# A change to a kernel

A Trainium2 kernel in Tile. Each change is traced through the code before it is run; then its result is given, and at the end why.

## The inputs

From the reference program:

~~~python
D_MODEL = 1024
BATCH = 1
SEQ = 512
DEPTH = 1
HEAD_DIM = 64
N_BRANCHES = 4
BRANCH_WIDTH = 256
RWKV_HEADS = 4
RWKV_WIDTH = RWKV_HEADS * HEAD_DIM
RWKV_DECAY_RANK = 64
RWKV_ICL_RANK = 64
RWKV_GATE_RANK = 128
RWKV_DECAY_SCALE = 0.606531
RWKV_LN_EPS = 64e-5
RWKV_COLS = 3 * RWKV_WIDTH + RWKV_DECAY_RANK + RWKV_ICL_RANK + RWKV_GATE_RANK
DIL_PATTERNS = ((128, 1), (512, 4), (2048, 16))
DIL_GROUPS = 3
DIL_HEADS_PER_GROUP = 4
DIL_HEADS = DIL_GROUPS * DIL_HEADS_PER_GROUP
DIL_QKV = DIL_HEADS * HEAD_DIM
DIL_COLS = 3 * DIL_QKV
DIFF_HEADS = 4
DIFF_QK_DIM = 32
DIFF_V_DIM = 2 * DIFF_QK_DIM
DIFF_Q_COLS = DIFF_HEADS * 2 * DIFF_QK_DIM
DIFF_V_COLS = DIFF_HEADS * DIFF_V_DIM
DIFF_COLS = 2 * DIFF_Q_COLS + DIFF_V_COLS
DIFF_QBLOCK = 128
DIFF_SUBLN_EPS = 1e-5
CONV_CHANNELS = 256
CONV_WIDTH = 31
CONV_COLS = 2 * CONV_CHANNELS
CONV_LN_EPS = 1e-5
GATE_COLS = N_BRANCHES * D_MODEL
IN_COLS = RWKV_COLS + DIL_COLS + DIFF_COLS + CONV_COLS + GATE_COLS
~~~

## The kernel

This version passes the check below. Parts that the changes do not touch are left out, as marked.

~~~python
import math
from contextlib import ExitStack
import numpy as np
import concourse.bass as bass
import concourse.tile as tile
from concourse import mybir
from concourse.masks import make_identity
F32 = mybir.dt.float32
F32R = mybir.dt.float32r
AF = mybir.ActivationFunctionType
ALU = mybir.AluOpType
AX = mybir.AxisListType
PSUM = bass.MemoryType.PSUM
DRAM = bass.MemoryType.DRAM
S, D, NT, KD = 512, 1024, 4, 8
RT = 6
# ... lines 17 to 22 stand in the diff
BIG = 1e30
VEC = [("gate_bias", 32), ("mu", 8), ("w0", 2), ("a0", 2), ("k_k", 2), ("k_a", 2), ("r_k", 2),
       ("mix_pre", 8), ("ffn_pre", 8), ("dw_b", 2), ("cln_g", 2), ("cln_b", 2), ("dw", 62)]
VOFF, _o = {}, 0
# ... lines 27 to 29 left out
NVEC = _o
# ... lines 31 to 43 left out
PIECES = {}
_W = [0]
# ... lines 46 to 84 left out
def kern(tc, A, dbg=None):
    nc = tc.nc
    W = A["wblk"]
    with ExitStack() as ctx:
        cp = ctx.enter_context(tc.tile_pool(name="const", bufs=1))
        wp = ctx.enter_context(tc.tile_pool(name="wts", bufs=2))
        hp_ = ctx.enter_context(tc.tile_pool(name="hT", bufs=1))
        ident = cp.tile([128, 128], F32, name="ident")
        make_identity(nc, ident)
        vec = cp.tile([128, NVEC], F32, name="vec")
        half_neg = cp.tile([128, 16], F32, name="half_neg")
# ... lines 96 to 98 left out
        def row_bc(pool, name, eng):
            w = dict(ROWS)[name]
            t = pool.tile([128, w], F32, name=f"row_{name}")
            eng.dma_start(out=t, in_=A["rows"][0:1, ROFF[name]:ROFF[name] + w].partition_broadcast(128)
                          if False else A["rows"][0:1, ROFF[name]:ROFF[name] + w].to_broadcast([128, w]))
            return t
        early = {}
        def wload(name, offset=None):
            if name in early:
                return early.pop(name)
# ... lines 109 to 115 stand in the diff
                    s = slice(c * w // 2, (c + 1) * w // 2)
                    nc.scalar.copy(out=hi[:, s], in_=raw[:, s])
                    nc.vector.tensor_tensor(out=lo[:, s], in0=raw[:, s], in1=hi[:, s].bitcast(F32), op=ALU.subtract)
            return hi, lo
        def split_from(ps, hi, lo):
            with tc.high_priority(offset=PRI):
                nc.scalar.copy(out=hi, in_=ps)
                nc.vector.tensor_tensor(out=lo, in0=ps, in1=hi.bitcast(F32), op=ALU.subtract)
# ... lines 124 to 127 left out
        h_hi = hp_.tile([128, KD, S], F32R, name="h_hi", tag="h_hi")
        h_lo = hp_.tile([128, KD, S], F32R, name="h_lo", tag="h_lo")
        def cm_gemm(ps, name, hh=(h_hi, h_lo), halves=(slice(0, S),)):
# ... lines 131 to 136 left out
        HALF = (slice(0, 256), slice(256, 512))
        def tm_gemm(ps, name, hh=(h_hi, h_lo)):
            for i in range(2):
                w = wload(f"{name}_{i}")
                for t in range(NT):
                    tt = slice(t * 128, (t + 1) * 128)
                    for kk in range(4):
                        k = i * 4 + kk
# ... lines 145 to 173 stand in the diff
                        nc.tensor.transpose(out=p[:, i, tt * 128:(tt + 1) * 128], in_=xn[tt][:, (2 * q + i) * 128:(2 * q + i + 1) * 128], identity=ident)
                with tc.high_priority(offset=PRI):
                    for i in range(2):
                        k = 2 * q + i
                        nc.scalar.activation(out=hh[0][:, k, tk], in_=p[:, i, :], func=AF.Copy, scale=V(gain, k))
                        nc.vector.scalar_tensor_tensor(out=hh[1][:, k, tk], in0=p[:, i, :], scalar=V(gain, k), in1=hh[0][:, k, tk].bitcast(F32),
                                                       op0=ALU.mult, op1=ALU.subtract)
        with ExitStack() as mx:
            mp = mx.enter_context(tc.tile_pool(name="mix", bufs=1))
# ... lines 183 to 189 stand in the diff
                    return ps.tile(shape, F32, name=name, tag="o", bufs=3)
                merged = hp_.tile([128, KD, S], F32, name="merged", tag="merged")
                def y_tiles(n):
                    return (mp.tile([128, 2, S], F32R, name=f"y_hi{n}", tag=f"y_hi{n in (0, 1)}"),
                            mp.tile([128, 2, S], F32R, name=f"y_lo{n}", tag=f"y_lo{n in (0, 1)}"))
                with tc.tile_pool(name="start", bufs=1) as sp:
# ... lines 196 to 210 stand in the diff
                def gates(n, y):
                    yh, yl = y
                    for d in range(KD):
                        g = gps(f"g{n}{d}")
                        w = cm_gemm(g, f"gate{n}{d}")
                        th = mp.tile([128, S], F32, name=f"th{n}{d}", tag="th", bufs=2)
                        with tc.high_priority(offset=PRI):
                            nc.scalar.activation(out=th, in_=g, func=AF.Tanh, bias=hb[:, n * 8 + d:n * 8 + d + 1], scale=0.5)
                        p = gps(f"p{n}{d}")
                        for kk in range(2):
                            c = slice((8 + kk) * 128, (9 + kk) * 128)
                            mm3(p, (w[0][:, c], w[1][:, c]), (yh[:, kk, :], yl[:, kk, :]), kk == 0, kk == 1)
                        with tc.high_priority(offset=PRI):
                            if first[0]:
                                nc.vector.scalar_tensor_tensor(out=merged[:, d, :], in0=th, scalar=1.0, in1=p, op0=ALU.add, op1=ALU.mult)
                            else:
                                nc.vector.scalar_tensor_tensor(out=th, in0=th, scalar=1.0, in1=p, op0=ALU.add, op1=ALU.mult)
                                nc.vector.tensor_tensor(out=merged[:, d, :], in0=merged[:, d, :], in1=th, op=ALU.add)
                    first[0] = False
# ... lines 230 to 234 left out
            x1 = hp_.tile([128, NT, D], F32, name="x1", tag="merged")
            ps = ctx.enter_context(tc.tile_pool(name="ps2", bufs=1, space=PSUM, reuse_waits="tile"))
            with ExitStack() as ox:
                op = ox.enter_context(tc.tile_pool(name="outp", bufs=1, side="right", reuse_waits="tile"))
# ... lines 239 to 249 left out
                for hf in range(2):
                    for j in range(4):
# ... lines 252 to 261 left out
                        with tc.high_priority(offset=PRI):
                            cj = slice(j * 256, (j + 1) * 256)
                            for tt in range(2):
                                t = 2 * hf + tt
                                nc.vector.tensor_tensor(out=ot[:, t, cj], in0=p[:, tt, :], in1=gpost[:, cj], op=ALU.mult)
                                jk = op.tile([128, 256], F32, name=f"jk{j}{t}", tag="jk", bufs=2)
                                nc.scalar.activation(out=jk, in_=p[:, tt, :], func=AF.Square, accum_out=oss[:, t, j:j + 1])
                    with tc.high_priority(offset=PRI):
                        for t in (2 * hf, 2 * hf + 1):
                            s1 = op.tile([128, 1], F32, name=f"os1{t}", tag="os1", bufs=2)
# ... lines 272 to 278 stand in the diff
            fp = fx.enter_context(tc.tile_pool(name="ffn", bufs=1, reuse_waits="tile"))
            fh, fl = [None] * NFF, [None] * NFF
            def f_tiles(f):
                if fh[f] is None:
                    fh[f] = fp.tile([128, S], F32R, name=f"fh{f}")
                    fl[f] = fp.tile([128, S], F32R, name=f"fl{f}")
            def gate_up(f, ts_, name):
                n = ts_.stop - ts_.start
# ... lines 287 to 339 left out
def conv_gemm(E, pool):
    nc, gps = E["nc"], E["gps"]
    u = pool.tile([128, 2, 30 + S], F32, name="cv_u", tag="cv_u")
    nc.gpsimd.memset(u[:, :, 0:30], 0.0)
    for m in range(2):
        pb = gps(f"cvb{m}")
        E["cm_gemm"](pb, f"conv_b{m}", halves=E["HALF"] if m == 0 else (slice(0, S),))
        th = pool.tile([128, S], F32, name=f"cv_th{m}", tag="cv_t", bufs=2)
        nc.scalar.activation(out=th, in_=pb, func=AF.Tanh, scale=0.5)
        pa = gps(f"cva{m}")
        E["cm_gemm"](pa, f"conv_a{m}", halves=E["HALF"] if m == 0 else (slice(0, S),))
        nc.vector.scalar_tensor_tensor(out=u[:, m, 30:], in0=th, scalar=1.0, in1=pa, op0=ALU.add, op1=ALU.mult)
    return u
def conv_chain(E, pool, u):
    nc, V, ident, sps = E["nc"], E["V"], E["ident"], E["sps"]
    wh = pool.tile([128, 62], F32, name="cv_w")
    nc.vector.tensor_scalar(out=wh, in0=E["vec"][:, VOFF["dw"]:VOFF["dw"] + 62], scalar1=0.5, scalar2=0.0, op0=ALU.mult, op1=ALU.add)
    acc = pool.tile([128, 2, S], F32, name="cv_acc")
    for m in range(2):
        nc.vector.tensor_scalar(out=acc[:, m, :], in0=u[:, m, 0:S], scalar1=wh[:, m * 31:m * 31 + 1], scalar2=V("dw_b", m),
                                op0=ALU.mult, op1=ALU.add)
        for j in range(1, 31):
            nc.vector.scalar_tensor_tensor(out=acc[:, m, :], in0=u[:, m, j:j + S], scalar=wh[:, m * 31 + j:m * 31 + j + 1],
                                           in1=acc[:, m, :], op0=ALU.mult, op1=ALU.add)
    with E["tc"].high_priority(offset=PRI):
        return conv_tail(E, pool, acc)
def conv_tail(E, pool, acc):
    nc, V, ident, sps = E["nc"], E["V"], E["ident"], E["sps"]
# ... lines 368 to 375 left out
        nc.scalar.copy(out=yt[:, 2 * q:2 * q + 2, :], in_=p)
    st = pool.tile([128, NT, 6], F32, name="cv_st")
# ... lines 378 to 385 left out
    nc.vector.tensor_scalar(out=hg, in0=E["vec"][:, VOFF["cln_g"]:VOFF["cln_g"] + 4], scalar1=0.5, scalar2=0.0, op0=ALU.mult, op1=ALU.add)
    y = E["y_tiles"](3)
    for m in range(2):
        p = sps([128, S], f"cvq{m}")
        for t in range(NT):
            nc.tensor.transpose(out=p[:, t * 128:(t + 1) * 128], in_=yt[:, t, m * 128:(m + 1) * 128], identity=ident)
        z = pool.tile([128, S], F32, name=f"cv_z{m}", tag="cv_t", bufs=2)
        nc.scalar.activation(out=z, in_=p, func=AF.Identity, scale=V("cln_g", m), bias=V("cln_b", m))
        nc.scalar.activation(out=acc[:, m, :], in_=p, func=AF.Tanh, scale=hg[:, m:m + 1], bias=hg[:, 2 + m:3 + m])
# ... lines 395 to 411 stand in the diff
    with E["tc"].high_priority(offset=PRI):
        for q in range(2):
            nc.scalar.copy(out=v[:, 2 * q:2 * q + 2, :], in_=p[q])
# ... lines 415 to 423 stand in the diff
        nc.gpsimd.dma_start(out=bias, in_=E["A"]["diffb"])
    ls = pool.tile([128, 2], F32, name="df_ls")
    lj = pool.tile([128, 32], F32, name="df_lj")
    for i in range(2):
        nc.vector.tensor_tensor_reduce(out=lj, in0=lam[:, i * 64:i * 64 + 32], in1=lam[:, i * 64 + 32:i * 64 + 64], scale=1.0, scalar=0.0,
                                       op0=ALU.mult, op1=ALU.add, accum_out=ls[:, i:i + 1])
    nc.scalar.activation(out=ls, in_=ls, func=AF.Exp)
    nlam = pool.tile([128, 1], F32, name="df_nl")
# ... lines 432 to 437 stand in the diff
        o = ops([128, 4, 64], f"dfo{t}")
        den = pool.tile([128, 4, 2], F32, name=f"df_den{t}", tag="df_den", bufs=2)
# ... lines 440 to 449 stand in the diff
                                               op0=ALU.add, op1=ALU.min, accum_out=nm)
                nc.scalar.activation(out=xx[:, :n], in_=xx[:, :n], func=AF.Exp, scale=-1.0, bias=nm, accum_out=den[:, h, m:m + 1])
                P.append(xx)
            c = pool.tile([128, 1], F32, name=f"df_c{t}{h}", tag="df_c", bufs=2)
# ... lines 454 to 460 stand in the diff
            nc.scalar.copy(out=pT[:, :t + 1, :], in_=pt[:, :t + 1, :])
            for j in range(t + 1):
                nc.tensor.matmul(out=o[:, h, :], lhsT=pT[:, j, :], rhs=X["v"][:, j, h * 64:(h + 1) * 64], start=(j == 0), stop=(j == t))
        r0 = pool.tile([128, 4], F32, name=f"df_r0{t}", tag="df_r0", bufs=2)
        nc.vector.reciprocal(out=r0, in_=den[:, :, 0])
        oo = pool.tile([128, 4, 64], F32, name=f"df_oo{t}", tag="df_oo", bufs=2)
        nc.vector.tensor_tensor(out=oo, in0=o, in1=r0.unsqueeze(2).to_broadcast([128, 4, 64]), op=ALU.mult)
        sq = pool.tile([128, 4, 64], F32, name=f"df_sq{t}", tag="df_sq", bufs=2)
        nc.scalar.activation(out=sq, in_=oo, func=AF.Square)
        ss = pool.tile([128, 4], F32, name=f"df_ss{t}", tag="df_ss", bufs=2)
        nc.vector.tensor_reduce(out=ss, in_=sq, axis=AX.X, op=ALU.add)
        r = E["rstd_of"](pool, ss, 4, 1.0 / 64, 1e-5, f"df{t}")
        nc.vector.tensor_tensor(out=oo, in0=oo, in1=r.unsqueeze(2).to_broadcast([128, 4, 64]), op=ALU.mult)
# ... lines 474 to 480 stand in the diff
    return y
def dil_v(E, pool):
    nc, gps = E["nc"], E["gps"]
    v = pool.tile([128, NT, 3, 256], F32, name="dl_v")
    for g in range(3):
        p = [gps(f"dlv{g}{q}").rearrange("p (a b) -> p a b", a=2) for q in range(2)]
        E["tm_gemm"](p, f"dil_v{g}")
        with E["tc"].high_priority(offset=PRI):
            for q in range(2):
# ... lines 490 to 559 stand in the diff
                    nc.vector.tensor_copy(out=pT[:, b0:b0 + bn, :], in_=pt[:, :bn, :])
# ... lines 561 to 579 stand in the diff
    om = pool.tile([128, 8], F32, name="rw_om")
    nc.vector.tensor_scalar(out=om, in0=E["vec"][:, VOFF["mu"]:VOFF["mu"] + 8], scalar1=-1.0, scalar2=1.0, op0=ALU.mult, op1=ALU.add)
    X = {}
    tags = dict(z="rw_z", r="rw_r", k="rw_kv", v="rw_kv")
    for nm, c in (("z", 6), ("k", 2), ("r", 0), ("v", 4)):
        o = pool.tile([128, 2, S], F32, name=f"rw_{nm}", tag=tags[nm], bufs=2 if nm in "kv" else 1)
        for m in range(2):
            p = gps(f"rw{nm}{m}")
            E["cm_gemm"](p, f"rw_{nm}{m}")
            pm = pool.tile([128, S + 1], F32, name=f"rw_pm{nm}{m}", tag="rw_t", bufs=RT)
            nc.gpsimd.memset(pm[:, 0:1], 0.0)
            nc.scalar.activation(out=pm[:, 1:], in_=p, func=AF.Copy, scale=V("mu", c + m))
            nc.vector.scalar_tensor_tensor(out=o[:, m, :], in0=p, scalar=om[:, c + m:c + m + 1], in1=pm[:, 0:S], op0=ALU.mult, op1=ALU.add)
        X[nm] = o
    return X
def rwkv_chain(E, pool, X):
# ... lines 596 to 611 stand in the diff
    nc.vector.tensor_scalar(out=hv[:, 6:8], in0=vec[:, VOFF["k_a"]:VOFF["k_a"] + 2], scalar1=-0.5, scalar2=1.0, op0=ALU.mult, op1=ALU.add)
    z = X["z"]
    nc.scalar.activation(out=z[0:64, 0, :], in_=z[0:64, 0, :], func=AF.Tanh)
    nc.scalar.activation(out=z[:, 1, :], in_=z[:, 1, :], func=AF.Tanh, scale=0.5)
    nc.vector.tensor_scalar(out=z[:, 1, :], in0=z[:, 1, :], scalar1=0.5, scalar2=0.5, op0=ALU.mult, op1=ALU.add)
    def tmp(name):
        return pool.tile([128, S], F32, name=name, tag="rw_t", bufs=RT)
    kr = pool.tile([128, 2, NT, 2, 128], F32, name="rw_kr")
    bW = pool.tile([128, 2, S], F32, name="rw_bW")
    kW = pool.tile([128, 2, S], F32, name="rw_kW")
    gT = pool.tile([128, 2, S], F32, name="rw_gT")
# ... lines 623 to 629 stand in the diff
            nc.tensor.transpose(out=p[:, c, :], in_=src[:, c * 128:(c + 1) * 128], identity=ident)
        nc.scalar.copy(out=dst[:, :, m * 128:(m + 1) * 128], in_=p)
    for m in range(2):
        ch = slice(m * 128, (m + 1) * 128)
        k, r, v = X["k"][:, m, :], X["r"][:, m, :], X["v"][:, m, :]
        c4 = lambda a: a.rearrange("p (c t) -> p c t", c=NT)
        pw = ops([128, S], f"rw_pw{m}")
        nc.tensor.matmul(out=pw, lhsT=ups[0:64, ch], rhs=z[0:64, 0, :], start=True, stop=True)
# ... lines 638 to 676 left out
        nc.scalar.copy(out=gT[:, m, :], in_=pg)
# ... lines 678 to 680 left out
    nc.vector.reciprocal(out=d2, in_=d2)
# ... lines 682 to 687 left out
    for c in range(NT):
        T = O[:, c]
        p = [ops([128, 2, 128], f"rw_pA{c}{i}") for i in range(2)]
        for q in range(2):
            for i in range(2):
                R = slice(i * 64, i * 64 + 64)
# ... lines 694 to 723 left out
    for c in range(NT):
# ... lines 725 to 737 left out
        nc.scalar.copy(out=ZT, in_=p)
        p = mm4(f"rw_p2{c}", K0T, O[:, c])
        nc.scalar.copy(out=Z, in_=p)
# ... lines 741 to 744 left out
        nc.scalar.copy(out=ZZ, in_=p)
# ... lines 746 to 750 left out
        for q in range(2):
            for i in range(2):
                R = slice(i * 64, i * 64 + 64)
# ... lines 754 to 758 left out
        for q in range(2):
            for i in range(2):
                R = slice(i * 64, i * 64 + 64)
# ... lines 762 to 779 left out
        nc.vector.tensor_copy(out=X0, in_=p)
        p = ops([128, 4, 64], f"rw_pW{c}")
        for h in range(4):
# ... lines 783 to 789 stand in the diff
        if c:
            for m in range(2):
                nc.tensor.matmul(out=po[:, m * 128:(m + 1) * 128], lhsT=kr[:, m, c, 1, :], rhs=Sm[m], start=False, stop=False)
        for h in range(4):
            hc = slice(h * 64, h * 64 + 64)
            nc.tensor.matmul(out=po[:, hc], lhsT=AR[:, h, :], rhs=Wt[:, hc], start=False, stop=(h == 3))
        if c < NT - 1:
            p = ops([128, 2, 64], f"rw_pS{c}")
            for h in range(4):
                hc = slice(h * 64, h * 64 + 64)
                R = slice((h % 2) * 64, (h % 2) * 64 + 64)
                nc.tensor.matmul(out=p[R, h // 2, :], lhsT=bk[:, 1, hc], rhs=vt[:, c, hc], start=(h < 2), stop=False)
            for h in range(4):
                hc = slice(h * 64, h * 64 + 64)
                R = slice((h % 2) * 64, (h % 2) * 64 + 64)
                nc.tensor.matmul(out=p[R, h // 2, :], lhsT=bk[:, 0, hc], rhs=Wt[:, hc], start=False, stop=(h >= 2))
            for m in range(2):
                if c:
                    nc.vector.tensor_scalar(out=SG[m], in0=Sm[m], scalar1=G[:, m, c:c + 1], scalar2=0.0, op0=ALU.mult, op1=ALU.add)
                for i in range(2):
                    R = slice(i * 64, i * 64 + 64)
# ... lines 811 to 815 left out
        st = pool.tile([128, 4, 6], F32, name=f"rw_st{c}", tag="rw_st", bufs=2)
# ... lines 817 to 830 left out
        p = ops([128, 2, 128], f"rw_py{c}")
        for m in range(2):
            nc.tensor.transpose(out=p[:, m, :], in_=oc[:, m * 128:(m + 1) * 128], identity=ident)
        nc.vector.tensor_tensor(out=gT[:, :, cs], in0=p, in1=gT[:, :, cs], op=ALU.mult)
    for m in range(2):
        E["split_from"](gT[:, m, :], y[0][:, m, :], y[1][:, m, :])
    return y
def dbg_y(E, name, y):
# ... lines 839 to 871 stand in the diff
            dbg_y(E, "yd", yd)
            gates(2, yd)
            dbg_y(E, "yl", yl)
            gates(1, yl)
def consts():
# ... lines 877 to 879 left out
    rel = p + 384 - c
    cs = np.float32(32.0 ** -0.5)
    sl = (2.0 ** (-8.0 * np.arange(1, 5) / 4)).astype(np.float32)
    tb = np.zeros((128, 4, 512), np.float32)
    for h in range(4):
        b = (-sl[h] * rel.astype(np.float32)).astype(np.float64) / np.float64(cs)
        tb[:, h] = np.where(rel >= 0, b, -BIG * 8)
    out["diffb"] = tb
    sl = (2.0 ** (-8.0 * np.arange(1, 13) / 12)).astype(np.float32).reshape(3, 4)
    tb = np.zeros((128, 4, 1280), np.float32)
    c1 = np.arange(128)[None, :]
    for h in range(4):
        def put(cols, rel, ok, g):
# ... lines 893 to 902 stand in the diff
    m[:, 1] = c1 >= p
    m[:, 2] = (c1 // 32) > (p // 32)
    out["masks"] = m
    out["reset"] = np.ascontiguousarray(np.broadcast_to((np.arange(512) % 128 != 0).astype(np.float32), (128, 512)))
# ... lines 907 to 909 left out
    out["sel"] = s
# ... lines 911 to 916 left out
def layout(inp):
    I = {k: np.asarray(v) for k, v in inp.items()}
    arr = {}
    W = np.empty(_W[0], np.float32)
    win = I["w_in"][0]
    def put(name, a):
        off, w = PIECES[name]
        W[off:off + 128 * w] = a.reshape(-1)
# ... lines 925 to 942 left out
    def cv(a):
        return a.reshape(-1, 128).T
    parts = dict(gate_bias=cv(I["gate_bias"]), mu=cv(I["rwkv_mu"]), w0=cv(I["rwkv_w0"]), a0=cv(I["rwkv_a0"]), k_k=cv(I["rwkv_k_k"]),
# ... lines 946 to 955 left out
def kernel(**inputs):
# ... lines 957 to 960 left out
    arrays, A = {}, {}
    for name, a in data.items():
        arrays[f"in_{name}_dram"] = a
        A[name] = nc.dram_tensor(f"in_{name}_dram", a.shape, mybir.dt.from_np(a.dtype), kind="ExternalInput").ap()
    A["out"] = nc.dram_tensor("out_0_dram", (S, D), F32, kind="ExternalOutput").ap()
# ... lines 966 to 969 left out
~~~

## The check

Each version is built for the chip and then run in the instruction-level simulator with its race detector on. The run must end, and the outputs must be finite and agree with the reference within bounds. A version can fail by a data race, a semaphore race, a deadlock, NaN or inf, wrong values, a read of memory that it has not written, or a refusal by the build. The simulator fills memory that was never written with NaN and refuses most reads of bytes that still belong to an earlier tile. Tile gives a tile its slot at its first write; tiles of one tag take their slots in the order in which the code first writes them, while other ready work may be reordered; a deadlock over slots is found when the kernel is built.

## Change 1, to the kernel above

~~~diff
--- before.py
+++ after.py
@@ -17,6 +17,7 @@
 WB = 2
 WR = 2
 FH = 3
+NJ = 4
 PRI = 3000
 DFF, NFF = 2816, 22
 DECAY = 0.606531
@@ -109,7 +110,9 @@
             off, w = PIECES[name]
             with tc.high_priority(offset=offset):
                 raw = wp.tile([128, 1280], F32, tag="raw", name=f"wr_{name}", bufs=WR)
-                nc.sync.dma_start(out=raw[:, :w], in_=W[off:off + 128 * w].rearrange("(p f) -> p f", p=128))
+                ld = nc.sync.dma_start(out=raw[:, :w], in_=W[off:off + 128 * w].rearrange("(p f) -> p f", p=128))
+                if name in ("conv_b0", "conv_a0"):
+                    tc.keep_in_program_order(ld)
                 hi = wp.tile([128, 1280], F32R, tag="whi", name=f"wh_{name}", bufs=WB)
                 lo = wp.tile([128, 1280], F32R, tag="wlo", name=f"wl_{name}", bufs=WB)
                 for c in range(2):
@@ -145,29 +148,27 @@
                         c = slice(kk * 256, (kk + 1) * 256)
                         mm3(ps[t // 2][:, t % 2, :], (hh[0][:, k, tt], hh[1][:, k, tt]), (w[0][:, c], w[1][:, c]),
                             k == 0 and t % 2 == 0, k == KD - 1 and t % 2 == 1)
+        pows = []
         def rstd_of(pool, var, n, scale, eps, name):
             m = pool.tile([128, n], F32, name=f"{name}_m", tag=f"rs_m{n}", bufs=2)
             nc.vector.tensor_scalar(out=m, in0=var, scalar1=scale, scalar2=eps, op0=ALU.mult, op1=ALU.add)
             r = pool.tile([128, n], F32, name=f"{name}_r", tag=f"rs_r{n}", bufs=2)
-            nc.gpsimd.tensor_tensor(out=r, in0=m, in1=half_neg[:, :n], op=ALU.pow)
+            pows.append(nc.gpsimd.tensor_tensor(out=r, in0=m, in1=half_neg[:, :n], op=ALU.pow))
             return r
-        def norm_transpose(xt, hf, gain, pool, ps, hh, pref, tag):
+        def norm_rows(xt, ts_, pool, pref):
             xn = []
-            for t in (2 * hf, 2 * hf + 1):
-                junk = pool.tile([128, D], F32, name=f"{pref}j{t}", tag=f"n_j{t % 2}", bufs=1)
-                ssq = pool.tile([128, 1], F32, name=f"{pref}s{t}", tag="n_s", bufs=2)
-                if t % 2 == 0:
-                    nc.scalar.activation(out=junk, in_=xt(t), func=AF.Square, accum_out=ssq)
-                else:
-                    nc.vector.tensor_tensor_reduce(out=junk, in0=xt(t), in1=xt(t), scale=1.0, scalar=0.0, op0=ALU.mult, op1=ALU.add, accum_out=ssq)
+            for t in ts_:
+                junk = pool.tile([128, D], F32, name=f"{pref}j{t}", tag=f"n_j{t % NJ}", bufs=1)
+                ssq = pool.tile([128, 1], F32, name=f"{pref}s{t}", tag="n_s", bufs=4)
+                nc.scalar.activation(out=junk, in_=xt(t), func=AF.Square, accum_out=ssq)
                 r = rstd_of(pool, ssq, 1, 1.0 / D, 1e-6, f"{pref}{t}")
-                if t % 2 == 0:
-                    nc.scalar.activation(out=junk, in_=xt(t), func=AF.Copy, scale=r)
-                else:
-                    nc.vector.tensor_scalar(out=junk, in0=xt(t), scalar1=r, scalar2=0.0, op0=ALU.mult, op1=ALU.add)
+                nc.vector.tensor_scalar(out=junk, in0=xt(t), scalar1=r, scalar2=0.0, op0=ALU.mult, op1=ALU.add)
                 xn.append(junk)
+            return xn
+        def norm_transpose(xn, hf, gain, ps, hh, pref, tags):
             tk = HALF[hf]
             for q in range(4):
+                tag = tags[q % len(tags)]
                 p = ps.tile([128, 2, 256], F32, name=f"{pref}p{hf}{q}", tag=tag[0], bufs=tag[1])
                 for i in range(2):
                     for tt in range(2):
@@ -183,7 +184,7 @@
             with ExitStack() as bx:
                 ps = bx.enter_context(tc.tile_pool(name="ps", bufs=1, space=PSUM))
                 def gps(name):
-                    return ps.tile([128, S], F32, name=name, tag="g", bufs=3)
+                    return ps.tile([128, S], F32, name=name, tag="g", bufs=2)
                 def sps(shape, name):
                     return ps.tile(shape, F32, name=name, tag="s", bufs=2)
                 def ops(shape, name):
@@ -196,15 +197,19 @@
                     with tc.high_priority():
                         xts = [sp.tile([128, D], F32, name=f"xt{t}") for t in range(NT)]
                         for t in range(2):
-                            nc.sync.dma_start(out=xts[t], in_=A["x"][t * 128:(t + 1) * 128, :])
-                        nc.sync.dma_start(out=vec, in_=A["vec"])
+                            tc.keep_in_program_order(nc.sync.dma_start(out=xts[t], in_=A["x"][t * 128:(t + 1) * 128, :]))
+                        tc.keep_in_program_order(nc.sync.dma_start(out=vec, in_=A["vec"]))
                     early["conv_b0"] = wload("conv_b0")
                     with tc.high_priority():
                         for t in range(2, NT):
-                            nc.sync.dma_start(out=xts[t], in_=A["x"][t * 128:(t + 1) * 128, :])
+                            tc.keep_in_program_order(nc.sync.dma_start(out=xts[t], in_=A["x"][t * 128:(t + 1) * 128, :]))
+                        xn = norm_rows(lambda t: xts[t], range(NT), sp, "hn")
                         for hf in range(2):
-                            norm_transpose(lambda t: xts[t], hf, "mix_pre", sp, ps, (h_hi, h_lo), "hn", ("s", 2))
-                env = dict(nc=nc, tc=tc, A=A, vec=vec, HALF=HALF, ps=ps, gps=gps, sps=sps, ops=ops, cm_gemm=cm_gemm, tm_gemm=tm_gemm,
+                            norm_transpose(xn[2 * hf:2 * hf + 2], hf, "mix_pre", ps, (h_hi, h_lo), "hn", (("s", 2), ("o", 3)))
+                def ups(shape, name):
+                    return ps.tile(shape, F32, name=name, tag="u", bufs=1)
+                after_norm = pows[-1].ins
+                env = dict(after_norm=after_norm, ups=ups, nc=nc, tc=tc, A=A, vec=vec, HALF=HALF, ps=ps, gps=gps, sps=sps, ops=ops, cm_gemm=cm_gemm, tm_gemm=tm_gemm,
                            wload=wload, V=V, row_bc=row_bc, rstd_of=rstd_of, ident=ident, cp=cp, mp=mp, split_from=split_from,
                            y_tiles=y_tiles, half_neg=half_neg, dbg=dbg, mm3=mm3)
                 first = [True]
@@ -272,7 +277,8 @@
                             nc.vector.tensor_reduce(out=s1, in_=oss[:, t, :], axis=AX.X, op=ALU.add)
                             r = rstd_of(op, s1, 1, 1.0 / D, 1e-6, f"on{t}")
                             nc.vector.scalar_tensor_tensor(out=x1[:, t, :], in0=ot[:, t, :], scalar=r, in1=xr[:, t, :], op0=ALU.mult, op1=ALU.add)
-                        norm_transpose(lambda t: x1[:, t, :], hf, "ffn_pre", op, ps, (h_hi, h_lo), "fn", ("t", 2))
+                        xn = norm_rows(lambda t: x1[:, t, :], (2 * hf, 2 * hf + 1), op, "fn")
+                        norm_transpose(xn, hf, "ffn_pre", ps, (h_hi, h_lo), "fn", (("t", 2),))
                 if dbg and "x1" in dbg:
                     nc.sync.dma_start(out=dbg["x1"].rearrange("(t p) d -> p t d", p=128), in_=x1)
         with ExitStack() as fx:
@@ -395,17 +401,21 @@
         nc.vector.scalar_tensor_tensor(out=z, in0=acc[:, m, :], scalar=1.0, in1=z, op0=ALU.add, op1=ALU.mult)
         y_split(E, y, m, z, 0.5)
     return y
+def spill(E, pool, p, name, dst):
+    nc = E["nc"]
+    parts = [pool.tile([128, S], F32R, name=f"{name}{i}", tag=f"spill{i}", bufs=2) for i in range(2)]
+    E["split_from"](p, parts[0], parts[1])
+    for i in range(2):
+        nc.gpsimd.dma_start(out=dst[i], in_=parts[i])
 def diff_gemm(E, pool):
     nc, gps = E["nc"], E["gps"]
     out = {}
     for nm in ("q", "k"):
-        t = pool.tile([128, 2, S], F32, name=f"df_{nm}")
+        out[nm] = E["dram"].tile([2, 2, 128, S], F32R, name=f"df_d{nm}")
         for m in range(2):
             p = gps(f"df{nm}{m}")
             E["cm_gemm"](p, f"diff_{nm}{m}")
-            with E["tc"].high_priority(offset=PRI):
-                nc.scalar.copy(out=t[:, m, :], in_=p)
-        out[nm] = t
+            spill(E, pool, p, f"df_{nm}{m}", out[nm][:, m])
     v = pool.tile([128, NT, 256], F32, name="df_v")
     p = [gps(f"dfv{q}").rearrange("p (a b) -> p a b", a=2) for q in range(2)]
     E["tm_gemm"](p, "diff_v")
@@ -415,9 +425,9 @@
     out["v"] = v
     return out
 def diff_chain(E, pool, X):
-    nc, ident, sps, ops = E["nc"], E["ident"], E["sps"], E["ops"]
+    nc, ident, sps, pps, ops = E["nc"], E["ident"], E["ops"], E["sps"], E["ups"]
     cs = float(np.float32(32.0 ** -0.5))
-    with E["tc"].high_priority(offset=PRI):
+    with E["tc"].high_priority(offset=PRI), E["tc"].issue_after(E["after_norm"]):
         lam = E["row_bc"](pool, "lam", nc.gpsimd)
         sg = E["row_bc"](pool, "subln", nc.gpsimd)
         bias = pool.tile([128, 4, S], F32, name="df_b")
@@ -432,6 +442,11 @@
     nc.vector.tensor_tensor(out=nlam, in0=ls[:, 1:2], in1=ls[:, 0:1], op=ALU.subtract)
     nc.vector.tensor_scalar(out=nlam, in0=nlam, scalar1=1.0, scalar2=-(0.8 - 0.6 * math.exp(0.0)), op0=ALU.mult, op1=ALU.add)
     nc.vector.tensor_scalar(out=sg, in0=sg, scalar1=1.0 - (0.8 - 0.6 * math.exp(0.0)), scalar2=0.0, op0=ALU.mult, op1=ALU.add)
+    st = {}
+    for nm, order in (("q", (0, 1, 0)), ("k", (0, 0, 1))):
+        st[nm] = pool.tile([96, 8, S], F32R, name=f"df_stack{nm}")
+        for r, i in enumerate(order):
+            nc.gpsimd.dma_start(out=st[nm][32 * r:32 * r + 32], in_=X[nm][i].rearrange("m (c d) t -> d (m c) t", d=32))
     yt = pool.tile([128, NT, 256], F32, name="df_yt")
     for t in range(NT):
         n = 128 * (t + 1)
@@ -440,10 +455,9 @@
         for h in range(4):
             P = []
             for m in range(2):
-                r0 = (h % 2) * 64 + m * 32
                 s = sps([128, S], f"dfs{t}{h}{m}")
-                nc.tensor.matmul(out=s[:, :n], lhsT=X["q"][r0:r0 + 32, h // 2, t * 128:(t + 1) * 128], rhs=X["k"][r0:r0 + 32, h // 2, :n],
-                                 start=True, stop=True)
+                w = max(n, 256)
+                nc.tensor.matmul(out=s[:, :w], lhsT=st["q"][:, 2 * h + m, t * 128:(t + 1) * 128], rhs=st["k"][:, 2 * h + m, :w], start=True, stop=True)
                 xx = pool.tile([128, S], F32, name=f"df_x{t}{h}{m}", tag="df_x", bufs=4)
                 nm = pool.tile([128, 1], F32, name=f"df_nm{t}{h}{m}", tag="df_nm", bufs=4)
                 nc.vector.tensor_tensor_reduce(out=xx[:, :n], in0=s[:, :n], in1=bias[:, h, S - n:], scale=-cs, scalar=BIG * 4,
@@ -454,7 +468,7 @@
             nc.vector.reciprocal(out=c, in_=den[:, h, 1:2])
             nc.vector.scalar_tensor_tensor(out=c, in0=c, scalar=den[:, h, 0:1], in1=nlam, op0=ALU.mult, op1=ALU.mult)
             nc.vector.scalar_tensor_tensor(out=P[0][:, :n], in0=P[1][:, :n], scalar=c, in1=P[0][:, :n], op0=ALU.mult, op1=ALU.add)
-            pt = sps([128, NT, 128], f"dfp{t}{h}")
+            pt = pps([128, NT, 128], f"dfp{t}{h}")
             for j in range(t + 1):
                 nc.tensor.transpose(out=pt[:, j, :], in_=P[0][:, j * 128:(j + 1) * 128], identity=ident)
             pT = pool.tile([128, NT, 128], F32, name=f"df_pT{t}{h}", tag="df_pT", bufs=2)
@@ -474,7 +488,7 @@
         nc.vector.tensor_tensor(out=yt[:, t, :], in0=oo.rearrange("p a b -> p (a b)"), in1=sg, op=ALU.mult)
     y = E["y_tiles"](2)
     for m in range(2):
-        p = sps([128, S], f"dfy{m}")
+        p = pps([128, S], f"dfy{m}")
         for t in range(NT):
             nc.tensor.transpose(out=p[:, t * 128:(t + 1) * 128], in_=yt[:, t, m * 128:(m + 1) * 128], identity=ident)
         E["split_from"](p, y[0][:, m, :], y[1][:, m, :])
@@ -490,70 +504,74 @@
                 nc.scalar.copy(out=v[:, 2 * q:2 * q + 2, g, :], in_=p[q])
     return v
 def dil_qk(E, pool, hp):
-    nc, gps = E["nc"], E["gps"]
-    q = pool.tile([128, 3, S], F32, name=f"dl_q{hp}", tag="dl_q", bufs=2)
-    k = pool.tile([128, 3, S], F32, name=f"dl_k{hp}", tag="dl_k", bufs=2)
+    gps = E["gps"]
+    out = {nm: [pool.tile([128, 3, S], F32R, name=f"dl_{nm}{i}{hp}") for i in range(2)] for nm in ("q", "k")}
     for g in range(3):
-        p = gps(f"dlq{hp}{g}")
-        E["cm_gemm"](p, f"dil_q{hp}{g}")
-        with E["tc"].high_priority(offset=PRI):
-            nc.scalar.copy(out=q[:, g, :], in_=p)
-        p = gps(f"dlk{hp}{g}")
-        E["cm_gemm"](p, f"dil_k{hp}{g}")
-        with E["tc"].high_priority(offset=PRI):
-            if g == 1:
-                nc.scalar.copy(out=k[:, g, :], in_=p)
-            else:
-                for j in range(NT):
-                    nc.scalar.copy(out=k[:, g, (3 - j) * 128:(4 - j) * 128], in_=p[:, j * 128:(j + 1) * 128])
-    return q, k
+        for nm in ("q", "k"):
+            p = gps(f"dl{nm}{hp}{g}")
+            E["cm_gemm"](p, f"dil_{nm}{hp}{g}")
+            E["split_from"](p, out[nm][0][:, g, :], out[nm][1][:, g, :])
+    return out
+def dil_qk_spill(E, pool, hp):
+    gps = E["gps"]
+    out = {nm: E["dram"].tile([2, 3, 128, S], F32R, name=f"dl_d{nm}{hp}") for nm in ("q", "k")}
+    for g in range(3):
+        for nm in ("q", "k"):
+            p = gps(f"dl{nm}{hp}{g}")
+            E["cm_gemm"](p, f"dil_{nm}{hp}{g}")
+            spill(E, pool, p, f"dl_{nm}{hp}{g}", out[nm][:, g])
+    return out
+def dil_qk_load(E, pool, hp, src):
+    out = {}
+    for nm in ("q", "k"):
+        out[nm] = [pool.tile([128, 3, S], F32R, name=f"dl_{nm}{i}{hp}") for i in range(2)]
+        for i in range(2):
+            E["nc"].gpsimd.dma_start(out=out[nm][i], in_=src[nm][i].rearrange("g p t -> p g t"))
+    return out
 def dil_chain(E, pool, hp, qk, v, y):
-    nc, ident, sps, ops = E["nc"], E["ident"], E["sps"], E["ops"]
-    q, k = qk
+    nc, ident, sps, pps, ops = E["nc"], E["ident"], E["ops"], E["sps"], E["ups"]
+    q, k = qk["q"], qk["k"]
     bias = pool.tile([128, 2, 1280], F32, name=f"dl_b{hp}", tag="dl_b", bufs=1)
-    with E["tc"].high_priority(offset=PRI):
+    with E["tc"].high_priority(offset=PRI), E["tc"].issue_after(E["after_norm"]):
         nc.gpsimd.dma_start(out=bias, in_=E["A"]["dilb"][:, 2 * hp:2 * hp + 2, :])
-    o = ops([128, S], f"dlo{hp}")
-    ob = ops([128, S], f"dlob{hp}")
+    z = pool.tile([128, S], F32, name=f"dl_z{hp}", tag="dl_z", bufs=1)
     for t in range(NT):
         n1 = 128 * (t + 1)
-        blocks = [(1, j) for j in range(t + 1)] + [(0, t)] + ([(0, t - 1)] if t else []) + [(2, j) for j in range(t, -1, -1)]
         n0 = 256 if t else 128
+        t0 = max(t - 1, 0)
+        tq = slice(t * 128, (t + 1) * 128)
         n = 2 * n1 + n0
-        segs = [(0, n1, 1, 0), (n1, n0, 0, (3 - t) * 128), (n1 + n0, n1, 2, (3 - t) * 128)]
+        segs = [(1, 0, n1, 384 - 128 * t), (2, 0, n1, 768 + 384 - 128 * t), (0, t0 * 128, n0, 512 if t else 640)]
+        blocks = [(g, k0 // 128 + b) for g, k0, w, _ in segs for b in range(w // 128)]
+        rden = pool.tile([128, 2], F32, name=f"dl_rd{hp}{t}", tag="dl_rd", bufs=2)
         PT = []
-        rden = pool.tile([128, 2], F32, name=f"dl_rd{hp}{t}", tag="dl_rd", bufs=2)
         for i in range(2):
             h = 2 * hp + i
             R = slice(i * 64, i * 64 + 64)
             X = pool.tile([128, 1280], F32, name=f"dl_x{h}{t}", tag="dl_x", bufs=2)
-            nb = (n + 511) // 512
             nm = pool.tile([128, 4], F32, name=f"dl_nm{h}{t}", tag="dl_nm", bufs=2)
-            cuts = [(0, 256, 384), (256, 128, 768)] if t == 0 else [(b * 512, min(512, n - b * 512), 384 - 128 * t + b * 512) for b in range(nb)]
-            banks = []
-            for b in range(nb):
-                s = sps([128, 512], f"dls{h}{t}{b}")
-                banks.append(s)
-                for (c0, cn, g, k0) in segs:
-                    a, e = max(c0, b * 512), min(c0 + cn, b * 512 + 512)
-                    if a < e:
-                        nc.tensor.matmul(out=s[:, a - b * 512:e - b * 512], lhsT=q[R, g, t * 128:(t + 1) * 128],
-                                         rhs=k[R, g, k0 + a - c0:k0 + e - c0], start=True, stop=True)
-                for ci, (a, w, tb) in enumerate(cuts):
-                    if a // 512 == b:
-                        nc.vector.tensor_tensor_reduce(out=X[:, a:a + w], in0=s[:, a - b * 512:a - b * 512 + w], in1=bias[:, i, tb:tb + w],
-                                                       scale=-0.125, scalar=BIG * 4, op0=ALU.add, op1=ALU.min, accum_out=nm[:, ci:ci + 1])
-            if len(cuts) > 1:
-                nc.vector.tensor_reduce(out=nm[:, 3:4], in_=nm[:, 0:len(cuts)], axis=AX.X, op=ALU.min)
-                nmx = nm[:, 3:4]
-            else:
-                nmx = nm[:, 0:1]
-            nc.scalar.activation(out=X[:, :n], in_=X[:, :n], func=AF.Exp, scale=-1.0, bias=nmx, accum_out=rden[:, i:i + 1])
+            c0 = 0
+            for si, (g, k0, w, tb) in enumerate(segs):
+                ww = max(w, 256)
+                if si == 0 or si == 2 or ww > 256:
+                    bank, b0 = sps([128, 512], f"dls{h}{t}{si}"), 0
+                else:
+                    b0 = 256
+                s = bank[:, b0:b0 + ww]
+                kk = slice(k0, k0 + ww)
+                nc.tensor.matmul(out=s, lhsT=q[0][R, g, tq], rhs=k[0][R, g, kk], start=True, stop=False)
+                nc.tensor.matmul(out=s, lhsT=q[0][R, g, tq], rhs=k[1][R, g, kk], start=False, stop=False)
+                nc.tensor.matmul(out=s, lhsT=q[1][R, g, tq], rhs=k[0][R, g, kk], start=False, stop=True)
+                nc.vector.tensor_tensor_reduce(out=X[:, c0:c0 + w], in0=s[:, :w], in1=bias[:, i, tb:tb + w],
+                                               scale=-0.125, scalar=BIG * 4, op0=ALU.add, op1=ALU.min, accum_out=nm[:, si:si + 1])
+                c0 += w
+            nc.vector.tensor_reduce(out=nm[:, 3:4], in_=nm[:, 0:3], axis=AX.X, op=ALU.min)
+            nc.scalar.activation(out=X[:, :n], in_=X[:, :n], func=AF.Exp, scale=-1.0, bias=nm[:, 3:4], accum_out=rden[:, i:i + 1])
             pT = pool.tile([128, 10, 128], F32, name=f"dl_pT{h}{t}", tag="dl_pT", bufs=2)
             nblk = len(blocks)
             for b0 in range(0, nblk, 4):
                 bn = min(4, nblk - b0)
-                pt = sps([128, 4, 128], f"dlp{h}{t}{b0}")
+                pt = pps([128, 4, 128], f"dlp{h}{t}{b0}")
                 for b in range(bn):
                     nc.tensor.transpose(out=pt[:, b, :], in_=X[:, (b0 + b) * 128:(b0 + b + 1) * 128], identity=ident)
                 if b0 == 4:
@@ -561,19 +579,19 @@
                 else:
                     nc.scalar.copy(out=pT[:, b0:b0 + bn, :], in_=pt[:, :bn, :])
             PT.append(pT)
+        o = ops([128, 2, 128], f"dlo{hp}{t}")
+        nc.vector.reciprocal(out=rden, in_=rden)
+        rb = pool.tile([128, 2, 64], F32, name=f"dl_rb{hp}{t}", tag="dl_rb", bufs=2)
+        nc.vector.tensor_copy(out=rb, in_=rden.unsqueeze(2).to_broadcast([128, 2, 64]))
+        nc.tensor.matmul(out=o[:, 1, :], lhsT=rb.rearrange("p a b -> p (a b)"), rhs=ident, start=True, stop=True)
         for b, (g, j) in enumerate(blocks):
             for i in range(2):
                 h = 2 * hp + i
-                nc.tensor.matmul(out=o[i * 64:i * 64 + 64, t * 128:(t + 1) * 128], lhsT=v[:, j, g, h * 64:h * 64 + 64], rhs=PT[i][:, b, :],
+                nc.tensor.matmul(out=o[i * 64:i * 64 + 64, 0, :], lhsT=v[:, j, g, h * 64:h * 64 + 64], rhs=PT[i][:, b, :],
                                  start=(b == 0), stop=(b == len(blocks) - 1))
-        nc.vector.reciprocal(out=rden, in_=rden)
-        rb = pool.tile([128, 2, 64], F32, name=f"dl_rb{hp}{t}", tag="dl_rb", bufs=2)
-        nc.vector.tensor_copy(out=rb, in_=rden.unsqueeze(2).to_broadcast([128, 2, 64]))
-        nc.tensor.matmul(out=ob[:, t * 128:(t + 1) * 128], lhsT=rb.rearrange("p a b -> p (a b)"), rhs=ident, start=True, stop=True)
-    obs = pool.tile([128, S], F32, name=f"dl_ob{hp}", tag="dl_ob", bufs=1)
-    nc.scalar.copy(out=obs, in_=ob)
-    z = pool.tile([128, S], F32, name=f"dl_z{hp}", tag="dl_z", bufs=1)
-    nc.vector.tensor_tensor(out=z, in0=o, in1=obs, op=ALU.mult)
+        ob = pool.tile([128, 128], F32, name=f"dl_ob{hp}{t}", tag="dl_ob", bufs=2)
+        nc.scalar.copy(out=ob, in_=o[:, 1, :])
+        nc.vector.tensor_tensor(out=z[:, tq], in0=o[:, 0, :], in1=ob, op=ALU.mult)
     E["split_from"](z, y[0][:, hp, :], y[1][:, hp, :])
 def rwkv_gemm(E, pool):
     nc, gps, V = E["nc"], E["gps"], E["V"]
@@ -596,16 +614,17 @@
     nc, A, V, ident, sps, ops = E["nc"], E["A"], E["V"], E["ident"], E["sps"], E["ops"]
     tc = E["tc"]
     vec = E["vec"]
-    ups = pool.tile([128, 512], F32, name="rw_ups")
-    nc.gpsimd.dma_start(out=ups, in_=A["rwup"])
-    msk = pool.tile([128, 3, 128], F32, name="rw_msk")
-    nc.gpsimd.dma_start(out=msk, in_=A["masks"])
-    rst = pool.tile([128, S], F32, name="rw_rst", tag="rw_t", bufs=RT)
-    nc.gpsimd.dma_start(out=rst, in_=A["reset"])
-    sel = pool.tile([128, 2], F32, name="rw_sel")
-    nc.gpsimd.dma_start(out=sel, in_=A["sel"])
-    lng = E["row_bc"](pool, "rln_g", nc.gpsimd)
-    lnb = E["row_bc"](pool, "rln_b", nc.gpsimd)
+    with tc.issue_after(E["after_norm"]):
+        ups = pool.tile([128, 512], F32, name="rw_ups")
+        nc.gpsimd.dma_start(out=ups, in_=A["rwup"])
+        msk = pool.tile([128, 3, 128], F32, name="rw_msk")
+        nc.gpsimd.dma_start(out=msk, in_=A["masks"])
+        rst = pool.tile([128, S], F32, name="rw_rst", tag="rw_t", bufs=RT)
+        nc.gpsimd.dma_start(out=rst, in_=A["reset"])
+        sel = pool.tile([128, 2], F32, name="rw_sel")
+        nc.gpsimd.dma_start(out=sel, in_=A["sel"])
+        lng = E["row_bc"](pool, "rln_g", nc.gpsimd)
+        lnb = E["row_bc"](pool, "rln_b", nc.gpsimd)
     hv = pool.tile([128, 8], F32, name="rw_hv")
     nc.vector.tensor_scalar(out=hv[:, 0:4], in0=vec[:, VOFF["w0"]:VOFF["w0"] + 4], scalar1=0.5, scalar2=0.0, op0=ALU.mult, op1=ALU.add)
     nc.vector.tensor_scalar(out=hv[:, 4:6], in0=vec[:, VOFF["k_a"]:VOFF["k_a"] + 2], scalar1=0.5, scalar2=0.0, op0=ALU.mult, op1=ALU.add)
@@ -623,7 +642,7 @@
     G = pool.tile([128, 2, NT], F32, name="rw_G")
     vt = pool.tile([128, NT, 256], F32, name="rw_vt")
     sums = pool.tile([128, 2, NT, 4], F32, name="rw_sums")
-    pss = ops([128, 2, NT, 4], "rw_pss")
+    pss = E["ups"]([128, 2, NT, 4], "rw_pss")
     def to_tokens(src, dst, m):
         p = ops([128, NT, 128], "rw_tt")
         for c in range(NT):
@@ -783,7 +802,7 @@
             nc.tensor.matmul(out=p[:, h, :], lhsT=K[:, h, :], rhs=X0[:, h * 64:h * 64 + 64], start=True, stop=True)
         Wt = pool.tile([128, 256], F32, name=f"rw_W{c}", tag="rw_W", bufs=2)
         nc.vector.tensor_tensor(out=Wt.rearrange("p (h v) -> p h v", h=4), in0=p, in1=nd2[:, c].unsqueeze(2).to_broadcast([128, 4, 64]), op=ALU.mult)
-        po = ops([128, 256], f"rw_po{c}")
+        po = E["ups"]([128, 256], f"rw_po{c}")
         for h in range(4):
             hc = slice(h * 64, h * 64 + 64)
             nc.tensor.matmul(out=po[:, hc], lhsT=BK[:, h, 1, :], rhs=vt[:, c, hc], start=(h == 0), stop=False)
@@ -839,33 +858,33 @@
     if E["dbg"] and name in E["dbg"]:
         nc = E["nc"]
         for i in range(2):
-            nc.sync.dma_start(out=E["dbg"][name][i], in_=y[i].bitcast(F32))
+            nc.gpsimd.dma_start(out=E["dbg"][name][i], in_=y[i].bitcast(F32))
 def branches(E, gates):
     tc = E["tc"]
     pool = lambda name, side="left", **k: tc.tile_pool(name=name, bufs=1, side=side, reuse_waits="tile", **k)
     with ExitStack() as cx:
         E["dram"] = cx.enter_context(tc.tile_pool(name="dram", bufs=1, space=DRAM))
-        dfx = cx.enter_context(pool("dfx"))
-        with ExitStack() as rx:
-            rw = rx.enter_context(pool("rw", "right"))
-            with pool("cv") as cv:
-                u = conv_gemm(E, cv)
-                X = rwkv_gemm(E, rw)
-                yr = rwkv_chain(E, rw, X)
-                yc = conv_chain(E, cv, u)
-                dbg_y(E, "yc", yc)
-                DX = diff_gemm(E, dfx)
-                gates(3, yc)
-            dlv = cx.enter_context(pool("dlv"))
-            v = dil_v(E, dlv)
-            dbg_y(E, "yr", yr)
+        with pool("dfx", "right") as dfx:
+            with pool("rw", "right") as rw:
+                with pool("cv") as cv:
+                    u = conv_gemm(E, cv)
+                    X = rwkv_gemm(E, rw)
+                    yr = rwkv_chain(E, rw, X)
+                    yc = conv_chain(E, cv, u)
+                    dbg_y(E, "yc", yc)
+                    DX = diff_gemm(E, dfx)
+                    gates(3, yc)
+                dlv = cx.enter_context(pool("dlv"))
+                v = dil_v(E, dlv)
+                d0 = dil_qk_spill(E, dfx, 0)
+                dbg_y(E, "yr", yr)
+            with pool("dfc") as df:
+                yd = diff_chain(E, df, DX)
+                gates(0, yr)
         dlq = cx.enter_context(pool("dlq"))
-        with pool("dfc") as df:
-            yd = diff_chain(E, df, DX)
-            qk0 = dil_qk(E, dlq, 0)
-            gates(0, yr)
         with pool("dlc") as dl:
             yl = E["y_tiles"](1)
+            qk0 = dil_qk_load(E, dlq, 0, d0)
             dil_chain(E, dl, 0, qk0, v, yl)
             qk1 = dil_qk(E, dlq, 1)
             dil_chain(E, dl, 1, qk1, v, yl)
@@ -893,10 +912,9 @@
             b = -sl[g, h] * rel.astype(np.float32)
             tb[:, h, cols] = np.where(ok, b * np.float32(8), np.float32(-BIG * 8))
         put(slice(0, 512), rel, (rel >= 0) & (rel % 4 == 0), 1)
-        put(slice(512, 640), p - c1, p >= c1, 0)
-        put(slice(640, 768), 128 + p - c1, c1 >= p, 0)
-        r2 = 128 * (c // 128) + p - (c % 128)
-        put(slice(768, 1280), r2, (r2 >= 0) & (r2 % 16 == 0), 2)
+        put(slice(512, 640), 128 + p - c1, c1 >= p, 0)
+        put(slice(640, 768), p - c1, p >= c1, 0)
+        put(slice(768, 1280), rel, (rel >= 0) & (rel % 16 == 0), 2)
     out["dilb"] = tb
     m = np.zeros((128, 3, 128), np.float32)
     m[:, 0] = c1 > p
~~~

### Trace

1. The hunks in order.
   - `NJ = 4`.
   - `wload`: keeps `ld`, and pins the loads of `conv_b0` and `conv_a0` in program order.
   - Norm: split into `norm_rows` (junk tags `n_j{t % NJ}`, `n_s` bufs 4) and `norm_transpose` (PSUM tags from a tuple); pows collected.
   - PSUM: tag `g` from 3 to 2 slots, new tag `u` with 1.
   - Start: x and vec loads pinned; `env` gains `after_norm` and `ups`.
   - FFN norm: uses the split pair.
   - `spill`, `diff_gemm`: q/k go as F32R hi/lo parts to DRAM tiles.
   - `diff_chain`: tags swapped, `issue_after`, 96-row stacks, F32R scores.
   - `dil_qk`, spill, load, `dil_chain`: F32R scores in three products, new segment order, output tile per token block.
   - `rwkv_chain`: `issue_after`; `rw_pss` and `po` move to `u`.
   - `branches`: pool nesting and order. `consts`: dilated bias columns.

2. Norm. In the first use `norm_rows` runs t = 0..3, with junk tags n_j0 to n_j3, one 4 KiB slot each, so all four rows live together. `xn[2*hf:2*hf+2]` gives two rows, and the transpose indexes `xn[tt]` for tt 0 and 1. In the FFN hf=0 uses n_j0 and n_j1, hf=1 uses n_j2 and n_j3. `r` has two slots under `rs_r1`, each read once by `tensor_scalar`, which frees it. `(("t", 2),)` has its comma, so `tags[q % 1]` is `("t", 2)`. The vector multiply overwrites junk after the scalar Square wrote it; that WAW on one tile is tracked.

3. PSUM count. g 2 + s 2 + o 3 + u 1 = 8 banks, exactly the eight that the Trainium skill's PSUM page gives. The norm's `[128,2,256]` fp32 tile is 2 KiB, one bank. Does any code hold three `g` tiles? `diff_v` and `dil_v` hold two; `gates` holds `g` until `th` and then `p`; conv holds `pb` until its Tanh, then `pa`. Two slots suffice.

4. Tag `u`, one slot. `rw_pss` is first written before any `po`. Does its last read precede `po` for c=0? Lines 638-687 are left out. `sums` has the same shape, and the d2 reciprocal stands before the first c loop, which suggests the evacuation is there, but that is not printed. Within one c, `po` is written by the BK, kr and AR matmuls, and the norm around `rw_st` follows. `dfo{t}` is read by `oo` inside trip t, before `dfo{t+1}`. `dlo{hp}{t}` is read by `ob` and `z` at the end of its trip. No printed trip needs two. The local `ups` in `rwkv_chain` is the SBUF weight tile; the PSUM helper is reached as `E["ups"]`, so the name clash does no harm.

5. `issue_after(E["after_norm"])`. `pows[-1].ins` is taken after the four start norms, so it is the gpsimd pow for t=3, traced before every block that uses it. The edge goes to earlier work; no cycle comes from it. The pinned sync loads depend on nothing later: x0, x1, vec, conv_b0, x2, x3, then conv_a0. Raw slots are 2, and conv_b0 and conv_a0 are the first two weights.

6. Spill dtype. Are DMAs of F32R legal here? The Trainium skill's DMA page says a float32r destination always casts and that casts are SWDGE only. Every one of these is `nc.gpsimd.dma_start`: spill, stack load, `dil_qk_load`. Closed. Shapes: `out[nm][:, m]` is [2,128,512], `dst[i]` [128,512], matching `parts[i]`.

7. Stacks. `X[nm][i]` is [2,128,512]; "m (c d) t -> d (m c) t" with d=32 gives [32,8,512], and m's step 128·512 equals four c steps of 32·512, so the merge is valid. Destination `st[nm][32r:32r+32]`, r=0..2, fills all 96 partitions through dim 0. The index `2*h+m` must equal `4*(h//2) + 2*(h%2) + m`: for h=3, m=1 both are 7. q order (hi, lo, hi) against k order (hi, hi, lo) gives hi·hi + lo·hi + hi·lo. At t=0 w=256, so `s[:, :256]` and key columns 0..255 are used, all written; the reduce reads only 128. The DRAM tiles are written by the spills in `diff_gemm`, earlier in the trace, under the same names.

8. Dilated segments. t=0: (1,0,128,384), (2,0,128,1152), (0,0,128,640). `ww`=256; si=0 takes a bank at column 0, si=1 goes to column 256, si=2 takes a new bank. t=1: widths 256, the same placement. t=2: width 384, so si=1 takes its own bank at b0=0. t=3: 512, 512, 256, with total n=1280, equal to X's width. Key slices: t=3 g0 is 256..512, in range.
   Does si=1's `start=True` in the shared bank spoil si=0? The first group ended, and the PSUM page says bits are cleared, not data. Same-bank accesses of two engines are serialised by the framework.

9. Bias. For g1, column 384-128t+c gives rel = p+128t-c; the new g2 table uses the same `rel` at offset 768. For g0 with t≥1, column 512 holds the previous block (128+p-c1), 640 the own block (p-c1); segment order is t-1 then t, and t=0 starts at 640. These agree with ascending keys; the old reversed k layout is gone on both sides. `blocks` comes from the same segs, so PT block b matches `v[:, j, g]`. `nm[:, 0:3]` are all written before the min.

10. Output tile. `o[:, 1, :]` is one finished matmul. Then b=0 starts `o[0:64, 0, :]` and `o[64:128, 0, :]`: different quadrants, so the interleaved groups keep separate bits, and column half 1 keeps its data. `z[:, tq]` fills four blocks before `split_from`.

11. Pools. Right: dfx, then rw on top; rw closes before dfx. Left: cv closes, dlv opens, dfc opens and closes, dlq, then dlc. Stack order holds. `df_v` lives in dfx, still open in `diff_chain`. The y tag for n=0 and 1: `gates(0, yr)` precedes the first write of `yl`; `yc` is read by `gates(3)` before `yd`.
    Space: dfx 8+4 KiB against the former 12. The dfc phase gains 32 KiB of stacks and loses 24 KiB of dlq and 8 KiB of nothing else; correction: df_q and df_k (8) are balanced by the spill tiles (8), so the phase grows about 8. The dlc phase has dlq 8×6=48 with dlv 12 and dlc about 34, some 94, over a printed base near 100, under about 208.

12. Weighing. No step reaches a failure. The riskiest new access is the shared bank at si=1 with `start=True`, closed by the completed `stop=True` group and the reduce reading only `s[:, :w]`. The unprinted last read of `rw_pss` remains the open point. The forecast is a pass.

Verdict before the run: it passes the check (chance of passing: 79 in 100).

### Result

The version passed the check.

## Why change 1 passed

A near version was refused by the build:

~~~text
ValueError: Not enough space for pool "dfc" with 70.1875 kb per partition, max_allocated=0 in MemoryType.SB. There was 60.625 kb per partition left
  Pool allocated at kernel.py:866
  line 970, in kernel: kern(tc, A)
  line 89, in kern: with ExitStack() as ctx:
~~~

From that version to this one (the hunks that bear on the fault; 8 others are left out):

~~~diff
--- before.py
+++ after.py
@@ -185,5 +185,5 @@
                 ps = bx.enter_context(tc.tile_pool(name="ps", bufs=1, space=PSUM))
                 def gps(name):
-                    return ps.tile([128, S], F32, name=name, tag="g", bufs=3)
+                    return ps.tile([128, S], F32, name=name, tag="g", bufs=2)
                 def sps(shape, name):
                     return ps.tile(shape, F32, name=name, tag="s", bufs=2)
@@ -207,6 +207,8 @@
                         for hf in range(2):
                             norm_transpose(xn[2 * hf:2 * hf + 2], hf, "mix_pre", ps, (h_hi, h_lo), "hn", (("s", 2), ("o", 3)))
+                def ups(shape, name):
+                    return ps.tile(shape, F32, name=name, tag="u", bufs=1)
                 after_norm = pows[-1].ins
-                env = dict(after_norm=after_norm, nc=nc, tc=tc, A=A, vec=vec, HALF=HALF, ps=ps, gps=gps, sps=sps, ops=ops, cm_gemm=cm_gemm, tm_gemm=tm_gemm,
+                env = dict(after_norm=after_norm, ups=ups, nc=nc, tc=tc, A=A, vec=vec, HALF=HALF, ps=ps, gps=gps, sps=sps, ops=ops, cm_gemm=cm_gemm, tm_gemm=tm_gemm,
                            wload=wload, V=V, row_bc=row_bc, rstd_of=rstd_of, ident=ident, cp=cp, mp=mp, split_from=split_from,
                            y_tiles=y_tiles, half_neg=half_neg, dbg=dbg, mm3=mm3)
@@ -400,15 +402,19 @@
         y_split(E, y, m, z, 0.5)
     return y
+def spill(E, pool, p, name, dst):
+    nc = E["nc"]
+    parts = [pool.tile([128, S], F32R, name=f"{name}{i}", tag=f"spill{i}", bufs=2) for i in range(2)]
+    E["split_from"](p, parts[0], parts[1])
+    for i in range(2):
+        nc.gpsimd.dma_start(out=dst[i], in_=parts[i])
 def diff_gemm(E, pool):
     nc, gps = E["nc"], E["gps"]
     out = {}
     for nm in ("q", "k"):
-        t = pool.tile([128, 2, S], F32, name=f"df_{nm}")
+        out[nm] = E["dram"].tile([2, 2, 128, S], F32R, name=f"df_d{nm}")
         for m in range(2):
             p = gps(f"df{nm}{m}")
             E["cm_gemm"](p, f"diff_{nm}{m}")
-            with E["tc"].high_priority(offset=PRI):
-                nc.scalar.copy(out=t[:, m, :], in_=p)
-        out[nm] = t
+            spill(E, pool, p, f"df_{nm}{m}", out[nm][:, m])
     v = pool.tile([128, NT, 256], F32, name="df_v")
     p = [gps(f"dfv{q}").rearrange("p (a b) -> p a b", a=2) for q in range(2)]
@@ -439,11 +445,7 @@
     st = {}
     for nm, order in (("q", (0, 1, 0)), ("k", (0, 0, 1))):
-        st[nm] = pool.tile([96, 2, 4, S], F32R, name=f"df_stack{nm}")
-        parts = [pool.tile([128, 2, S], F32R, name=f"df_{nm}p{i}", tag=f"df_p{i}", bufs=1) for i in range(2)]
-        nc.scalar.copy(out=parts[0], in_=X[nm])
-        nc.vector.tensor_tensor(out=parts[1], in0=X[nm], in1=parts[0].bitcast(F32), op=ALU.subtract)
+        st[nm] = pool.tile([96, 8, S], F32R, name=f"df_stack{nm}")
         for r, i in enumerate(order):
-            for c in range(4):
-                nc.gpsimd.dma_start(out=st[nm][32 * r:32 * r + 32, :, c, :], in_=parts[i][32 * c:32 * c + 32, :, :])
+            nc.gpsimd.dma_start(out=st[nm][32 * r:32 * r + 32], in_=X[nm][i].rearrange("m (c d) t -> d (m c) t", d=32))
     yt = pool.tile([128, NT, 256], F32, name="df_yt")
     for t in range(NT):
@@ -514,6 +513,22 @@
             E["split_from"](p, out[nm][0][:, g, :], out[nm][1][:, g, :])
     return out
+def dil_qk_spill(E, pool, hp):
+    gps = E["gps"]
+    out = {nm: E["dram"].tile([2, 3, 128, S], F32R, name=f"dl_d{nm}{hp}") for nm in ("q", "k")}
+    for g in range(3):
+        for nm in ("q", "k"):
+            p = gps(f"dl{nm}{hp}{g}")
+            E["cm_gemm"](p, f"dil_{nm}{hp}{g}")
+            spill(E, pool, p, f"dl_{nm}{hp}{g}", out[nm][:, g])
+    return out
+def dil_qk_load(E, pool, hp, src):
+    out = {}
+    for nm in ("q", "k"):
+        out[nm] = [pool.tile([128, 3, S], F32R, name=f"dl_{nm}{i}{hp}") for i in range(2)]
+        for i in range(2):
+            E["nc"].gpsimd.dma_start(out=out[nm][i], in_=src[nm][i].rearrange("g p t -> p g t"))
+    return out
 def dil_chain(E, pool, hp, qk, v, y):
-    nc, ident, sps, ops = E["nc"], E["ident"], E["ops"], E["sps"]
+    nc, ident, sps, pps, ops = E["nc"], E["ident"], E["ops"], E["sps"], E["ups"]
     q, k = qk["q"], qk["k"]
     bias = pool.tile([128, 2, 1280], F32, name=f"dl_b{hp}", tag="dl_b", bufs=1)
@@ -862,15 +877,15 @@
                 dlv = cx.enter_context(pool("dlv"))
                 v = dil_v(E, dlv)
+                d0 = dil_qk_spill(E, dfx, 0)
                 dbg_y(E, "yr", yr)
-            dlq0 = cx.enter_context(pool("dlq0"))
             with pool("dfc") as df:
                 yd = diff_chain(E, df, DX)
-                qk0 = dil_qk(E, dlq0, 0)
                 gates(0, yr)
-        dlq1 = cx.enter_context(pool("dlq1"))
+        dlq = cx.enter_context(pool("dlq"))
         with pool("dlc") as dl:
             yl = E["y_tiles"](1)
+            qk0 = dil_qk_load(E, dlq, 0, d0)
             dil_chain(E, dl, 0, qk0, v, yl)
-            qk1 = dil_qk(E, dlq1, 1)
+            qk1 = dil_qk(E, dlq, 1)
             dil_chain(E, dl, 1, qk1, v, yl)
             dbg_y(E, "yd", yd)
~~~

The place where the near version failed is SBUF while `dfc` is open; by the same recount this version has less to spare in the `dlc` phase. The near version's message gives the rule, that a pool must fit in what is left: `dfc` needed 70.1875 kb and 60.625 was left.

There, `dlq0` was entered before `with pool("dfc")` and held four F32R tiles `[128, 3, S]`, 4 × 6 = 24 KiB. `dfc` also held the two `df_p` tiles, 4 KiB each.

This version spills the first pair's q and k with `d0 = dil_qk_spill(E, dfx, 0)`, enters `dlq` only after `dfc` closes, and reloads with `dil_qk_load`. Recounted from the printed shapes, about 84.6 KiB is left and `dfc` needs about 62.2 KiB.

Moving the 24 KiB is the decisive step: dropping the `df_p` tiles alone would still need 62.1875 against 60.625 (this mix was not run). The spill tiles do not take the space back: `dfx` is 2 tags × 2 × 2 KiB plus `df_v` 4 = 12 KiB, as before with `df_q`, `df_k` and `df_v`.

PSUM is kept at eight banks by `bufs=2` on `g`: 2 + 2 + 3 + 1, where three `g` slots beside the new `u` would make nine.

On a chip. No chip run of this version is shown, and a pass in the simulator leaves that open.

The trace in hindsight. Step 11 came nearest: it found `dlq` no longer open during `dfc`, and its 12, 32, 24 and 48 KiB hold on recount. It formed no total for `dfc` itself and step 12 ranked the shared score bank as riskiest, whereas the near run shows that SBUF space for `dfc` was what that version lacked. Step 4 rested on left-out lines for the last read of `rw_pss`; the pass settles that this build found no slot deadlock there.

To carry over. When a change adds large tiles to one phase's pool, total that pool against every pool still open around it, and check whether a tile needed only in a later phase is allocated before it.
